# A change to a kernel

A Trainium2 kernel in raw Bass. Each change is traced through the code before it is run; then its result is given, and at the end why.

## The inputs

From the reference program:

~~~python
D_MODEL = 1024
BATCH = 1
SEQ = 256
DEPTH = 2
HEAD_DIM = 64
BRANCH_DIM = 512
CONV_CH = BRANCH_DIM
CONV_K = 3
ATT_HEADS = BRANCH_DIM // HEAD_DIM
ATT_DIM = ATT_HEADS * HEAD_DIM
RWKV_HEADS = BRANCH_DIM // HEAD_DIM
RWKV_DIM = RWKV_HEADS * HEAD_DIM
DECAY_LORA = 64
AAA_LORA = 64
GATE_LORA = 128
N_BRANCH = 3
MIX_DIM = CONV_CH + ATT_DIM + RWKV_DIM
MOBA_BLOCK = 256
MOBA_TOPK = 3
MOBA_Q_CHUNK = 32
ROPE_THETA = 10000.0
D_FF = 2816
N_EXPERTS = 8
EXPERT_TOPK = 2
MOE_ROWS = 256
LN_EPS = 1e-5
GN_EPS = 64e-5
DN_ALPHA = (2 * DEPTH) ** 0.25
DN_BETA = (8 * DEPTH) ** -0.25
N_DENSE = (DEPTH + 1) // 2
N_MOE = DEPTH // 2
IN_SPLITS = [CONV_CH] * 3 + [ATT_DIM] * 3 + [RWKV_DIM] * 3 + [DECAY_LORA, AAA_LORA, GATE_LORA] + [D_MODEL] * N_BRANCH
P_TOTAL = sum(IN_SPLITS)
SHIFT_DIM = 3 * RWKV_DIM + DECAY_LORA + AAA_LORA + GATE_LORA
kernel_name = "hybrid_conv_moba_rwkv7_deepnorm_moe"
_drawn_inputs = setup_inputs
def setup_inputs(seed: int = 0) -> dict:
    key = jax.random.key(seed)
    ks = jax.random.split(key, 32)
    n = lambda i, shape, s: jax.random.normal(ks[i], shape, jnp.float32) * s
    L = DEPTH
    return {
        "x": n(0, (BATCH, SEQ, D_MODEL), 1.0),
        "w_in": n(1, (L, D_MODEL, P_TOTAL), D_MODEL ** -0.5),
        "conv_w": n(2, (L, CONV_K, CONV_CH), CONV_K ** -0.5),
        "shift_mu": jax.random.uniform(ks[3], (L, SHIFT_DIM), jnp.float32),
        "decay_w0": jax.random.uniform(ks[4], (L, RWKV_DIM), jnp.float32, -4.0, 0.5),
        "decay_w2": n(5, (L, DECAY_LORA, RWKV_DIM), 0.1 * DECAY_LORA ** -0.5),
        "aaa_a0": n(6, (L, RWKV_DIM), 0.1),
        "aaa_w2": n(7, (L, AAA_LORA, RWKV_DIM), AAA_LORA ** -0.5),
        "gate_w2": n(8, (L, GATE_LORA, RWKV_DIM), GATE_LORA ** -0.5),
        "k_k": 1.0 + n(9, (L, RWKV_DIM), 0.1),
        "k_a": 1.0 + n(10, (L, RWKV_DIM), 0.1),
        "r_k": n(11, (L, RWKV_HEADS, HEAD_DIM), 0.1),
        "gn_g": 1.0 + n(12, (L, RWKV_DIM), 0.1),
        "gn_b": n(13, (L, RWKV_DIM), 0.02),
        "w_branch": n(14, (L, MIX_DIM, D_MODEL), BRANCH_DIM ** -0.5),
        "w_out": n(15, (L, D_MODEL, D_MODEL), D_MODEL ** -0.5 * DN_BETA),
        "ln1_g": 1.0 + n(16, (L, D_MODEL), 0.1),
        "ln1_b": n(17, (L, D_MODEL), 0.02),
        "ln2_g": 1.0 + n(18, (L, D_MODEL), 0.1),
        "ln2_b": n(19, (L, D_MODEL), 0.02),
        "ffn_w_gate": n(20, (N_DENSE, D_MODEL, D_FF), D_MODEL ** -0.5),
        "ffn_w_up": n(21, (N_DENSE, D_MODEL, D_FF), D_MODEL ** -0.5),
        "ffn_w_down": n(22, (N_DENSE, D_FF, D_MODEL), D_FF ** -0.5 * DN_BETA),
        "router_w": n(23, (N_MOE, D_MODEL, N_EXPERTS), D_MODEL ** -0.5),
        "moe_w_gate": n(24, (N_MOE, N_EXPERTS, D_MODEL, D_FF), D_MODEL ** -0.5),
        "moe_w_up": n(25, (N_MOE, N_EXPERTS, D_MODEL, D_FF), D_MODEL ** -0.5),
        "moe_w_down": n(26, (N_MOE, N_EXPERTS, D_FF, D_MODEL), D_FF ** -0.5 * DN_BETA),
    }
def setup_inputs(seed=0):
    import zlib
    import numpy as np
    out = dict(_drawn_inputs(seed))
    spreads = {}
    factors = {'decay_w2': 8.0, 'aaa_a0': 5.771, 'k_k': 8.0, 'k_a': 2.775, 'gn_g': 3.312, 'gn_b': 8.0}
    for name, (base, spread) in spreads.items():
        noise = np.random.default_rng([zlib.crc32(name.encode()), seed]).standard_normal(out[name].shape)
        drawn = base * np.exp(spread * noise) if base else spread * noise
        out[name] = __import__('jax').numpy.asarray(drawn.astype(out[name].dtype))
    for name, factor in factors.items():
        out[name] = (out[name] * factor).astype(out[name].dtype)
    return out
~~~

## The kernel

This version passes the check below. Parts that the changes do not touch are left out, as marked.

~~~python
import math
from contextlib import ExitStack
import numpy as np
import concourse.bass as bass
from concourse import mybir
F32 = mybir.dt.float32
F32R = mybir.dt.float32r
I32 = mybir.dt.int32
U32 = mybir.dt.uint32
ALU = mybir.AluOpType
ACT = mybir.ActivationFunctionType
AX = mybir.AxisListType
P = 128
T = 256
D = 1024
KD = D // P
NT = T // P
L = 2
HD = 64
BR = 512
# ... lines 21 to 23 left out
NE = 8
# ... lines 25 to 31 left out
C_ID, C_BLK, C_ROT, C_SI, C_LEV = 0, P, 2 * P, 3 * P, 5 * P
C_COS = C_LEV + LEVELS * P
C_SIN = C_COS + T
C_END = C_SIN + T
E_ONE, E_IOTA, E_I8, E_END = 0, P, 3 * P, 3 * P + NE
R_TOP, R_EXP, R_IDX, R_GATE, R_ONE, R_TWO, R_MASK, R_POS, R_SUM, R_END = 0, 8, 10, 12, 16, 24, 32, 40, 48, 56
PAR, NPAR = {}, 0
# ... lines 39 to 43 left out
SEGMENTS = (("lora", 4608, 1, 1), ("rkv", 3072, 6, 6), ("conv", 0, 6, 6), ("gate0", 4864, 4, 4), ("branch0", 0, 2, 4),
# ... lines 45 to 48 left out
MIX_UNITS = sum(s[2] for s in SEGMENTS)
MIX_JOBS = sum(s[3] for s in SEGMENTS)
# ... lines 51 to 56 left out
def layer_unit(l):
    return l * (MIX_UNITS + FFN_UNITS)
# ... lines 59 to 91 left out
def trunk(nc, x, x_t, w_in, w_branch, w_out, w2, gate_w2, par, const, const_att, const_moe, ln_gb,
          router, ffn_gate, ffn_up, ffn_down, moe_gate, moe_up, moe_down, out):
    ctx = ExitStack()
    with ctx:
        place = {"at": -(-nc.sbuf_base // 64) * 64}
        def sb_at(name, shape, offset, dt=F32):
            return nc.alloc_sbuf_tensor_at(name, shape, dt, offset=offset)
# ... lines 99 to 111 left out
        xtok = sb_at("xtok", [P, NT, D], xtok_at)
        cst = sb("cst", [P, C_END])
        prm = sb("prm", [P, L, NPAR])
        small = sb("small", [P, 128])
        w2_s = sb("w2_s", [P, 2, BR])
        gw2_s = sb("gw2_s", [P, BR])
        arena = place["at"]
        rkvl = sb("rkvl", [P, 14, T])
        share = sb("share", [P, 12, T])
        sgate = sb("sgate", [P, KD, T])
        t1, t2, t3, t4, t6, td = (sb(f"t_{n}", [P, 2, T]) for n in ("a", "r", "k", "g", "b", "d"))
        ar = sb("ar", [P, 4, 2, 2, P])
        sc_at = place["at"]
# ... lines 125 to 128 left out
        vtok = sb("vtok", [P, NT, 2 * P])
        bktok = sb("bktok", [P, 2, 2 * P])
        g_s = u_s = sb("gu_s", [P, 4, HD])
        s_s = sb("s_s", [P, 2, P])
        assert place["at"] <= nc.sbuf_usable_end, (place["at"], nc.sbuf_usable_end)
        end_of_sbuf = place["at"]
        dsh = sb_at("dsh", [P, 14, T], sc_at)
        place["at"] = sc_at
        qp = sb("qp", [P, 8, T])
        pr = sb("pr", [P, 8, 3, P])
        vatt = sb("vatt", [P, NT, BR])
        cat = sb("cat", [P, 3 * P])
        assert place["at"] <= end_of_sbuf
        place["at"] = arena
        xf = sb("xf", [P, KD, T])
        facc = sb("facc", [P, NT, D])
        y_sb = sb("y_sb", [P, D])
# ... lines 146 to 149 left out
        selgt = sb("selgt", [P, T])
        cmo = sb("cmo", [P, E_END])
        rt_s = sb("rt_s", [P, KD, NE])
        route = sb("route", [P, NT, R_END])
        idx = sb("idx", [P, NT, 8], U32)
        flag = sb("flag", [P, 2], I32)
        posm = sb("posm", [P, NT, NE])
        gsel = sb("gsel", [P, NT, NE])
        assert place["at"] <= sc_at
        gb = sb_at("gb", [P, 2, D], sc_at)
        W = [nc.alloc_psum_tensor(f"W{i}", [P, 512], F32) for i in range(3)]
        Y = [nc.alloc_psum_tensor(f"Y{i}", [P, 512], F32) for i in range(4)]
        E = nc.alloc_psum_tensor("E", [P, 512], F32)
        spill = nc.dram_tensor("x_spill", (T, D), F32, kind="Internal").ap()
        ident = cst[:, C_ID:C_ID + P]
# ... lines 165 to 176 left out
        S = {}
        def sem(name):
            if name not in S:
                S[name] = ctx.enter_context(nc.semaphore(name))
            return S[name]
# ... lines 182 to 190 left out
            def link(ins):
                n[0] += 1
                ins.then_inc(s, 1)
                eng.wait_ge(s, n[0])
# ... lines 195 to 197 left out
        def _(sp):
            def load(u, i, first, second):
                if u >= 3:
# ... lines 201 to 203 left out
                    sp.wait_ge(hi_done, split)
                    sp.wait_ge(lo_pool, split)
                    if u - 3 >= DVE_U0 or u == 3:
                        sp.wait_ge(lo_dve, split_dve)
                sp.dma_start(*first).then_inc(raw_full[u % 3], 16)
                sp.dma_start(*second).then_inc(raw_full[u % 3], 16)
# ... lines 210 to 213 left out
            def load_gate_up(u, i, wg, wu, row, col):
                d = raw[u % 3][:].rearrange("p (k c) -> p k c", k=KD)
                g, v = (w[bass.ds(row, D), bass.ds(col, P)].rearrange("(k p) c -> p k c", p=P) for w in (wg, wu))
# ... lines 217 to 222 left out
            def pair_loads(u, i, wg, wu, wd, row_in, row_hid):
                with sp.Fori(1, NPAIR) as j:
# ... lines 225 to 228 left out
            for k in range(4):
                c = slice(2 * k, 2 * k + 2)
                sp.dma_start(xf[:, c, :], x_t[:, c, :]).then_inc(sem(f"x_full{k}"), 16)
# ... lines 232 to 240 stand in the diff
                    elif kind.startswith("branch"):
                        for q in range(n):
                            load_rows(u + q, 0, w_branch[l, :, q * 512:(q + 1) * 512], where * BR, BT)
                    elif n % 3 == 0 and u >= 3:
                        with sp.Fori(0, n // 3) as i:
                            for s in range(3):
                                load_cols(u + s, i, w_in[l], where + 256 * s + 768 * i)
# ... lines 248 to 253 stand in the diff
                    load_gate_up(u + 1, 0, ffn_gate, ffn_up, 0, P)
                    pair_loads(u, 0, ffn_gate, ffn_up, ffn_down, 0, 0)
            def expert_loads(u):
                def first_pair(v, i, row):
                    load_gate_up(v, i, moe_gate, moe_up, row, 0)
                    load_gate_up(v + 1, i, moe_gate, moe_up, row, P)
                first_pair(u, 0, 0)
                with sp.Fori(0, NE - 1) as e:
                    pair_loads(u, NPAIR * e, moe_gate, moe_up, moe_down, D * e, DFF * e)
                    first_pair(u + 3, NPAIR * e + NPAIR - 1, D * e + D)
                pair_loads(u, NPAIR * (NE - 1), moe_gate, moe_up, moe_down, D * (NE - 1), DFF * (NE - 1))
            expert_loads(MOE_U0)
            sp.wait_ge(sem("flag_ready"), 1)
            with sp.If(sp.value_load(flag[0:1, 0:1], min_val=0, max_val=1)):
                expert_loads(END_U)
            for t in range(NT):
                sp.wait_ge(sem("out_ready"), t + 1)
                sp.dma_start(out[t * P:(t + 1) * P, :], xtok[:, t, :]).then_inc(sem("out_stored"), 16)
            sp.wait_ge(sem("out_stored"), 16 * NT)
        @block.tensor
        def _(pe):
# ... lines 275 to 330 left out
            def units(l, kind, a, b):
                u0, j0 = layer_unit(l) + UNIT0[kind], l * MIX_JOBS + JOB0[kind]
                if kind == "out":
                    for q in range(a, b):
                        out_unit(l, q, u0 + q).then_inc(w_used, 1)
# ... lines 336 to 341 left out
            def transpose(out_ap, in_ap):
                return nc.tensor.transpose(out_ap, in_ap, ident)
# ... lines 344 to 348 left out
            def lora_w(l, p):
                n = 2 * l + p
                if n == 0:
                    pe.wait_ge(sem("cst_full"), 16)
                if p == 0:
                    pe.wait_ge(sem("w2_full"), 16 * (l + 1))
# ... lines 355 to 456 left out
            def finish(l, p):
# ... lines 458 to 461 left out
                pe.wait_ge(sem("gw2_full"), 16 * (l + 1))
# ... lines 463 to 516 left out
                            last.then_inc(sem("xnt_done"), 1)
# ... lines 518 to 552 left out
            def first_pair(u, i, g, nt, fresh=None):
                gate_up(u, i, (0, 2 * g), nt, fresh)
                gate_up(u + 1, i, (1, 2 * g + 1), nt)
# ... lines 556 to 562 left out
            def middle_pairs(u, i, g, nt, n=None, follow=False):
                if n is None:
                    pair(u, i, g, nt, 1)
                    with pe.Fori(2, NPAIR) as j:
                        pair(u, i, g, nt, j)
                    return
                pair(u, i, g, nt, 1, lambda: pe.wait_ge(sem("facc_ready"), n + 1))
                with pe.Fori(2, NPAIR // 2) as j:
                    pair(u, i, g, nt, j)
                if follow:
                    pe.wait_ge(sem("sel_ready"), n + 2)
                    select_rows(0)
                with pe.Fori(NPAIR // 2, NPAIR - 1) as j:
                    pair(u, i, g, nt, j)
                if follow:
                    select_rows(1)
                pair(u, i, g, nt, NPAIR - 1)
# ... lines 580 to 594 left out
            def experts(u, g, q):
# ... lines 596 to 612 left out
                first_pair(u, 0, g, 1)
                with pe.Fori(0, NE - 1) as e:
                    expert(e, True)
                expert(NE - 1, False)
# ... lines 617 to 619 left out
            for l in range(L):
                for name, *args in TIMELINE:
                    if name in handlers:
                        handlers[name](l, *args)
                norm_transposes(2 * l)
                if l == 0:
                    first_pair(MIX_UNITS, 0, 0, NT, 1)
                    middle_pairs(MIX_UNITS, 0, 0, NT)
# ... lines 628 to 638 stand in the diff
            nc.tensor.matmul(Y[0][:, 32:40], strict, m0, start=True, stop=True)
            nc.tensor.matmul(Y[0][:, 40:48], ones, m0, start=True, stop=False)
            nc.tensor.matmul(Y[0][:, 40:48], strict, m1, start=False, stop=True)
            nc.tensor.matmul(Y[0][:, 48:56], ones, m0, start=True, stop=False)
            nc.tensor.matmul(Y[0][:, 48:56], ones, m1, start=False, stop=True).then_inc(sem("place_done"), 1)
            pe.wait_ge(sem("xtok_ready"), 3)
            experts(MOE_U0, NPAIR, 0)
            with pe.If(pe.value_load(flag[0:1, 0:1], min_val=0, max_val=1)):
                experts(END_U, NPAIR * (NE + 1), NE)
        @block.scalar
        def _(act):
            link = chained(act, "act_chain")
            A = nc.scalar.activation
            def split_hi(u, i=0):
                act.wait_ge(raw_full[u % 3], UD * (u // 3 + 1 + i))
                if u >= 3:
                    act.wait_ge(w_used, u - 2 + 3 * i)
                A(w_hi[u % 3][:], raw[u % 3][:], ACT.Copy).then_inc(hi_done, 1)
            def out_of_bank(kind, q, u, j):
                act.wait_ge(w_used, u + 1)
                dst = {"lora": rkvl[:, 12:14, :], "rkv": rkvl[:, 2 * q:2 * q + 2, :], "conv": share[:, 2 * q:2 * q + 2, :],
                       "qkv": share[:, 2 * q:2 * q + 2, :]}.get(kind, sgate[:, (2 * q) % KD:(2 * q) % KD + 2, :])
                A(dst, tiles(W[j % 3][:]), ACT.Sigmoid if kind.startswith("gate") else ACT.Copy)\
                    .then_inc(bank_free[j % 3], 1)
            def units(l, kind, a, b):
                u0, j0 = layer_unit(l) + UNIT0[kind], l * MIX_JOBS + JOB0[kind]
                if kind == "qkv":
                    act.wait_ge(sem("o_hi_ready"), 3 * l + 1)
                    act.wait_ge(sem("o_lo_ready"), 3 * l + 1)
                if kind in ("gate1", "gate2"):
                    wait_jobs(act, l * MIX_JOBS + JOB0[f"branch{int(kind[-1]) - 1}"] + 4)
                if kind == "out" or kind.startswith("branch"):
                    for q in range(a, b):
# ... lines 672 to 679 stand in the diff
                A(rkvl[:, 13, :], rkvl[:, 13, :], ACT.Sigmoid).then_inc(sem("lora_in_ready"), 1)
            def rate_w(l, p):
                n = 2 * l + p
                act.wait_ge(sem("lora_done"), 2 * n + 1)
                if n == 0:
                    act.wait_ge(sem("prm_full"), 16)
                if n:
                    act.wait_ge(sem("decayed_ready"), n)
                for m in range(2):
                    last = A(t1[:, m, :], tiles(E[:])[:, m, :], ACT.Sigmoid, bias=par_col(l, "w0", 2 * p + m))
                last.then_inc(sem("rate_w_ready"), 1)
            def rate_a(l, p):
                act.wait_ge(sem("lora_done"), 2 * (2 * l + p) + 2)
                for m in range(2):
                    last = A(t4[:, m, :], tiles(E[:])[:, m, :], ACT.Sigmoid, bias=par_col(l, "a0", 2 * p + m))
                last.then_inc(sem("rates_ready"), 1)
            def exps(l, p):
                n = 2 * l + p
                act.wait_ge(sem("decay_ready"), n + 1)
                A(t1[:], t1[:], ACT.Exp, scale=-KAPPA)
                A(t3[:], t2[:], ACT.Exp, scale=KAPPA).then_inc(sem("act_t3"), 1)
                act.wait_ge(sem("act_t3"), n + 1)
                A(t2[:], t2[:], ACT.Exp, scale=-KAPPA)
                A(state_decay[p], state_decay[p], ACT.Exp, scale=-KAPPA).then_inc(sem("exp_ready"), 1)
            def knorm(l, p):
                act.wait_ge(sem("ss_done"), 2 * l + p + 1)
                A(td[:].rearrange("p m t -> p (m t)"), E[:], ACT.Sqrt).then_inc(sem("knorm_ready"), 1)
            def tok(l, p):
                act.wait_ge(sem("tok_done"), 2 * l + p + 1)
                A(vtok[:].rearrange("p c v -> p (c v)"), E[:], ACT.Copy)
                A(bktok[:].rearrange("p c v -> p (c v)"), Y[0][:], ACT.Copy).then_inc(sem("tok_ready"), 1)
            def copy_x(n, v):
                at = 2 * (LEVELS - 1) * n + 2 * v
                for c in range(NT):
                    act.wait_ge(sem("x_done"), at + c + 1)
                    A(xm[:, 4 * c:4 * c + 4, :], tiles(Y[c][:], 4), ACT.Copy).then_inc(sem("x_ready"), 1)
            def invert(l, p):
                copy_x(2 * l + p, 0)
            def level(l, p, v):
                n = 2 * l + p
                at = 2 * (LEVELS - 1) * n + 2 * (v - 1)
                for c in range(NT):
                    act.wait_ge(sem("mx_done"), at + c + 1)
                    A(mt[:, 4 * c:4 * c + 4, :], tiles(Y[c][:], 4), ACT.Copy).then_inc(sem("mx_ready"), 1)
# ... lines 724 to 730 left out
            def heads(l):
                act.wait_ge(sem("pass_done"), 2 * l + 2)
                act.dma_start(cat[:], const_att).then_inc(sem("cat_full"), 16)
                if l == 0:
                    act.dma_start(w2_s[:], w2[1]).then_inc(sem("w2_full"), 16)
                    act.dma_start(gw2_s[:], gate_w2[1]).then_inc(sem("gw2_full"), 16)
# ... lines 737 to 753 left out
            def probs_t(l):
                for h in range(8):
                    act.wait_ge(sem("pt_done"), 8 * l + h + 1)
                    A(pr[:, h, :, :].rearrange("p s q -> p (s q)"), Y[h % 3][:, 0:3 * P], ACT.Copy).then_inc(sem("pt_ready"), 1)
            def att_out(l):
                act.wait_ge(w_used, layer_unit(l) + UNIT0["branch1"] + 2)
                act.wait_ge(sem("att_done"), 2 * l + 1)
                A(o_hi[:, 0:2, :], tiles(E[:]), ACT.Copy).then_inc(sem("o_half_ready"), 1)
                act.wait_ge(sem("att_done"), 2 * l + 2)
                A(o_hi[:, 2:4, :], tiles(Y[3][:]), ACT.Copy).then_inc(sem("o_hi_ready"), 1)
                act.wait_ge(sem("o_lo_ready"), 3 * l + 3)
                act.dma_start(gb[:], ln_gb[2 * l]).then_inc(sem("gb_full"), 16)
            def osplit(l, b):
                src = share if b == 0 else rkvl
# ... lines 768 to 771 left out
                act.wait_ge(w_used, layer_unit(l) + (UNIT0["branch0"] + 2 if b else 0))
                A(o_hi[:], src[:, 0:BT, :], ACT.Copy).then_inc(sem("o_hi_ready"), 1)
            def msplit(l, half):
                for q in (2 * half, 2 * half + 1):
                    act.wait_ge(sem("gated"), 8 * l + 4 + q + 1)
                    c = slice(2 * q, 2 * q + 2)
                    A(x_hi[:, c, :], merged[:, c, :], ACT.Copy).then_inc(sem("mhi_ready"), 1)
# ... lines 779 to 782 left out
                if l:
                    act.wait_ge(sem("spilled"), 16)
                act.dma_start(xtok[:], (spill if l else x).rearrange("(n p) d -> p n d", p=P)).then_inc(sem("xres_full"), 16)
                if l:
                    act.dma_start(cmo[:], const_moe).then_inc(sem("cmo_full"), 16)
                    act.dma_start(rt_s[:], router).then_inc(sem("cmo_full"), 16)
            def ln_scale(m):
                for t in range(NT):
                    act.wait_ge(sem("ln_var_ready"), NT * m + t + 1)
                    A(small[:, 50 + t:51 + t], small[:, 81 + 2 * t:82 + 2 * t], ACT.Sqrt, bias=small[:, 9:10])\
                        .then_inc(sem("ln_sd_ready"), 1)
            def ln_split(m):
                for k in range(4):
                    act.wait_ge(sem("xf_ready"), 4 * m + k + 1)
                    A(x_hi[:, 2 * k:2 * k + 2, :], xf[:, 2 * k:2 * k + 2, :], ACT.Copy).then_inc(sem("x_hi_ready"), 1)
            def silu(f, nt, used):
# ... lines 799 to 801 left out
                    act.wait_ge(sem("hid_ready"), f - 1)
                A(sil[:, odd, 0:nt, :], tiles(W[odd][:])[:, 0:nt, 0:P], ACT.Silu).then_inc(sem("silu_ready"), 1)
            def hid_hi(g, nt, used):
# ... lines 805 to 812 stand in the diff
            def pair(u, i, g, nt, j, ahead):
                v, w = u + 3 * (i + j - 1), i + j - 1
                split_hi(u + 4, w)
                silu((0, 2 * (g + j)), nt, v + 3)
                hid_hi(g + j - 1, nt, v + 2)
                split_hi(u + 5, w)
                silu((1, 2 * (g + j) + 1), nt, v + 4)
                if ahead:
                    split_hi(u + 6, w)
            def middle_pairs(u, i, g, nt, ahead=True):
                with act.Fori(1, NPAIR if ahead else NPAIR - 1) as j:
                    pair(u, i, g, nt, j, True)
                if not ahead:
                    pair(u, i, g, nt, NPAIR - 1, False)
            def rows_hi(n):
                act.wait_ge(sem("rows_done"), 2 * n + 2)
                for s in range(2):
                    last = A(x_hi[:, 4 * s:4 * s + 4, 0:P], tiles(Y[2 + s][:], 4), ACT.Copy)
                last.then_inc(sem("rows_hi"), 1)
            def last_down(u, i, g, nt, ahead=True, n=None):
# ... lines 833 to 836 left out
                if ahead and n is not None:
                    rows_hi(n + 1)
                if ahead:
                    split_hi(u + 4, i + NPAIR - 1)
            def experts(u, g, q, cold):
                def expert(e, follow):
                    n = q + e
                    middle_pairs(u, NPAIR * e, g + NPAIR * e, 1, follow)
                    last_down(u, NPAIR * e, g + NPAIR * e, 1, follow, n)
                    act.wait_ge(w_used, u + FFN_UNITS * (e + 1))
                    for h in range(2):
                        last = A(y_sb[:, h * 512:(h + 1) * 512], Y[h][:], ACT.Copy)
                    last.then_inc(sem("yrows_ready"), 1)
                    if follow:
                        first_pair(u + FFN_UNITS, NPAIR * e, g + NPAIR * e + NPAIR, 1)
                if cold:
                    split_hi(u)
                    split_hi(u + 1)
                rows_hi(q)
                first_pair(u, 0, g, 1)
# ... lines 857 to 892 stand in the diff
            act.dma_start(gb[:], ln_gb[3]).then_inc(sem("gb_full"), 16)
            experts(MOE_U0, NPAIR, 0, False)
            act.wait_ge(sem("flag_ready"), 1)
            with act.If(act.value_load(flag[0:1, 0:1], min_val=0, max_val=1)):
                experts(END_U, NPAIR * (NE + 1), NE, True)
            ln_scale(3)
        @block.gpsimd
        def _(pool):
            link = chained(pool, "pool_chain")
            def split_lo(u, i=0):
                pool.wait_ge(hi_done, u + 1 + 3 * i)
                c = slice(UN - POOL_MOE if u >= DVE_U0 or u == 0 else 0, UN)
                nc.gpsimd.tensor_tensor(w_lo[u % 3][:, c], raw[u % 3][:, c], w_hi[u % 3][:, c].bitcast(F32), ALU.subtract)\
                    .then_inc(lo_pool, 1)
# ... lines 907 to 921 stand in the diff
                        split_lo(u + 4 + s, i + j - 1)
                if ahead:
# ... lines 924 to 927 left out
            def experts(u, cold):
                for s in range(0 if cold else 2, 4):
                    split_lo(u + s)
                with pool.Fori(0, NE - 1) as e:
# ... lines 932 to 934 left out
                ffn(u, NPAIR * (NE - 1), False)
            nc.gpsimd.memset(small[:], 0.0).then_inc(sem("pool_zero"), 1)
            pool.wait_ge(sem("pool_zero"), 1)
            link(nc.gpsimd.memset(small[:, 8:9], GN_EPS))
            nc.gpsimd.memset(small[:, 9:10], LN_EPS).then_inc(sem("eps_ready"), 1)
            split_lo(0)
            split_lo(1)
            nc.gpsimd.memset(ar[:], 0.0).then_inc(sem("ar_zero"), 1)
            for l in range(L):
# ... lines 944 to 955 stand in the diff
                experts(END_U, True)
        @block.vector
        def _(dve):
# ... lines 959 to 963 left out
            def split_lo(u, i=0):
                dve.wait_ge(hi_done, u + 1 + 3 * i)
                c = slice(0, UN - POOL_MOE)
                V.tensor_tensor(w_lo[u % 3][:, c], raw[u % 3][:, c], w_hi[u % 3][:, c].bitcast(F32), ALU.subtract)\
                    .then_inc(lo_dve, 1)
            def units(l, kind, a, b):
                u0, j0 = layer_unit(l) + UNIT0[kind], l * MIX_JOBS + JOB0[kind]
                for q in range(a, b):
                    if u0 + q + 2 >= DVE_U0:
                        split_lo(u0 + q + 2)
                    if kind.startswith("branch"):
                        gate_unit(l, int(kind[-1]), q, u0 + q, j0 + 2 * q)
            def gate_unit(l, b, q, u, j):
                if q == 0:
                    wait_jobs(dve, l * MIX_JOBS + JOB0[f"branch{b}"])
                    if b == 0 and l:
                        dve.wait_ge(sem("spilled"), 16)
# ... lines 981 to 993 left out
            def shift(l, q):
                wait_jobs(dve, l * MIX_JOBS + (JOB0["lora"] if q == 6 else JOB0["rkv"] + q) + 1)
# ... lines 996 to 1062 left out
            def decayed(l, p):
# ... lines 1064 to 1067 left out
                for s, src in ((0, t1), (1, t2)):
                    for h in range(2):
                        rows = slice(h * HD, (h + 1) * HD)
                        last = V.tensor_copy(arv[rows, :, h, :, s, :], src[rows].rearrange("p m (c t) -> p m c t", c=NT))
# ... lines 1072 to 1075 left out
                mark(V.tensor_tensor(rkvl[:, 2 * p:2 * p + 2, :], tiles(Y[3][:]), rkvl[:, 8 + 2 * p:10 + 2 * p, :], ALU.mult),
                     "bonus_ready", n + 1)
            def mask_level(n, v, c):
                return V.tensor_tensor(mt[:, 4 * c:4 * c + 4, :], sc[:, 4 * c:4 * c + 4, 0, :], level_mask(v), ALU.mult)
            def scores(l, p):
                n = 2 * l + p
                si = cst[:, C_SI:C_SI + 2 * P].unsqueeze(1).to_broadcast([P, 2, 2 * P])
                for u in range(8):
                    dve.wait_ge(sem("score_done"), 8 * n + u + 1)
                    mark(V.tensor_tensor(sc[:, u].rearrange("p (b s) t -> p b (s t)", b=2), tiles(Y[(1 + u) % 4][:]), si, ALU.mult),
                         "score_ready", 8 * n + u + 1)
            def invert(l, p):
                n = 2 * l + p
                for c in range(NT):
                    link(mask_level(n, 0, c))
                    mark(V.tensor_tensor(xt[:, 4 * c:4 * c + 4, :], mt[:, 4 * c:4 * c + 4, :],
                                         ident.unsqueeze(1).to_broadcast([P, 4, P]), ALU.add),
# ... lines 1093 to 1095 left out
            def level(l, p, v):
                n = 2 * l + p
                for c in range(NT):
                    dve.wait_ge(sem("dxt_done"), 2 * (LEVELS - 1) * n + 2 * (v - 1) + c + 1)
                    mark(V.tensor_tensor(xt[:, 4 * c:4 * c + 4, :], xt[:, 4 * c:4 * c + 4, :], tiles(Y[2 + c][:], 4), ALU.add),
# ... lines 1101 to 1132 left out
            def rope(l, s):
                src = share[:, 2 * s:2 * s + 2, :]
# ... lines 1135 to 1169 left out
            def osplit(l, b):
                dve.wait_ge(sem("o_hi_ready"), 3 * l + b + 1)
                V.tensor_tensor(o_lo[:], (rkvl if b else share)[:, 0:BT, :], o_hi[:].bitcast(F32), ALU.subtract)\
                    .then_inc(sem("o_lo_ready"), 1)
            def msplit(l, half):
                for q in (2 * half, 2 * half + 1):
                    dve.wait_ge(sem("mhi_ready"), 4 * l + q + 1)
                    c = slice(2 * q, 2 * q + 2)
                    V.tensor_tensor(x_lo[:, c, :], merged[:, c, :], x_hi[:, c, :].bitcast(F32), ALU.subtract)\
                        .then_inc(sem("mlo_ready"), 1)
            def layer_norm(m, src, added=None, used=0):
                def moments(t, h):
                    if added and h == 0:
# ... lines 1183 to 1186 left out
                    part = src[:, t, h * 512:(h + 1) * 512]
                    if added:
                        link(V.scalar_tensor_tensor(part, part, ALPHA, added(t, h), ALU.mult, ALU.add))
                    link(V.bn_stats(small[:, 56 + 12 * t + 6 * h:62 + 12 * t + 6 * h], part))
# ... lines 1191 to 1197 stand in the diff
                                         small[:, 54 + t:55 + t], ALU.subtract, ALU.mult), "xn_ready", NT * m + t + 1)
                moments(0, 0)
                moments(0, 1)
# ... lines 1201 to 1204 left out
            def feature_major(m, l, which):
                def lo(k):
                    dve.wait_ge(sem("x_hi_ready"), 4 * (m + 1) + k + 1)
                    c = slice(2 * k, 2 * k + 2)
                    V.tensor_tensor(x_lo[:, c, :], xf[:, c, :], x_hi[:, c, :].bitcast(F32), ALU.subtract)\
                        .then_inc(sem("x_lo_ready"), 1)
                split = m < 2
                for k in range(4):
                    dve.wait_ge(sem("xnt_done"), 4 * m + k + 1)
                    for kk in (2 * k, 2 * k + 1):
                        last = V.tensor_scalar(xf[:, kk, :], tiles(NB[k][:])[:, kk % 2, :], par_col(l, f"ln{which}_g", kk),
                                               par_col(l, f"ln{which}_b", kk), ALU.mult, ALU.add)
# ... lines 1217 to 1228 left out
            def hid_lo(g, nt):
                dve.wait_ge(sem("hhi_ready"), g + 1)
                V.tensor_tensor(o_lo[:, 0:2, 0:nt * P], tiles(W[2][:])[:, :, 0:nt * P],
                                o_hi[:, 0:2, 0:nt * P].bitcast(F32), ALU.subtract).then_inc(sem("hlo_ready"), 1)
# ... lines 1233 to 1235 left out
            def first_pair(u, i, g, nt):
                expert_lo(u + 2, i, nt)
                hidden((0, 2 * g), nt, g)
                expert_lo(u + 3, i, nt)
                hidden((1, 2 * g + 1), nt, g)
# ... lines 1241 to 1248 left out
            def middle_pairs(u, i, g, nt, ahead=True, e=None, choose=None):
                start = 1
                if e is not None:
                    pair(u, i, g, nt, 1, True)
                    choose(e, ahead)
                    start = 2
                with dve.Fori(start, NPAIR if ahead else NPAIR - 1) as j:
                    pair(u, i, g, nt, j, True)
                if not ahead:
                    pair(u, i, g, nt, NPAIR - 1, False)
            def rows_lo(n):
                dve.wait_ge(sem("rows_hi"), n + 1)
                for s in range(2):
                    c = slice(4 * s, 4 * s + 4)
                    last = V.tensor_tensor(x_lo[:, c, 0:P], tiles(Y[2 + s][:], 4), x_hi[:, c, 0:P].bitcast(F32), ALU.subtract)
                last.then_inc(sem("rows_ready"), 1)
            def last_down(u, i, g, nt, ahead=True, n=None):
                hid_lo(g + NPAIR - 1, nt)
                if ahead and n is not None:
                    rows_lo(n + 1)
                if ahead:
                    expert_lo(u + 4, i + NPAIR - 1, nt)
            def routing():
                dve.wait_ge(sem("logits_done"), 1)
                i8 = cmo[:, E_I8:E_I8 + NE].unsqueeze(1).to_broadcast([P, NT, NE])
                def cols(a, n=NE):
                    return route[:, :, a:a + n]
# ... lines 1276 to 1285 stand in the diff
                V.tensor_tensor(cols(R_ONE), i8, each(R_IDX), ALU.is_equal)
                link(V.tensor_tensor(cols(R_TWO), i8, each(R_IDX + 1), ALU.is_equal))
                mark(V.tensor_tensor(cols(R_MASK), cols(R_ONE), cols(R_TWO), ALU.add), "mask_ready", 1)
                dve.wait_ge(sem("gexp_ready"), 1)
                link(V.tensor_scalar(cols(R_GATE, 1), cols(R_EXP, 1), 1.0, None, ALU.add))
                link(V.reciprocal(cols(R_GATE, 1), cols(R_GATE, 1)))
# ... lines 1292 to 1294 left out
                V.tensor_tensor(gsel[:], cols(R_ONE), cols(R_TWO), ALU.add)
                dve.wait_ge(sem("place_done"), 1)
                place = Y[0][:, 32:48].rearrange("p (t e) -> p t e", t=NT)
                link(V.scalar_tensor_tensor(cols(R_POS), place, 1.0, cols(R_MASK), ALU.add, ALU.mult))
                link(V.tensor_scalar(posm[:], cols(R_POS), -1.0, None, ALU.add))
                link(V.reduce_max(small[:, 48:49], Y[0][:, 48:56], AX.X))
                mark(V.tensor_scalar(flag[:, 0:1], small[:, 48:49], P + 0.5, None, ALU.is_gt), "flag_ready", 1)
            def experts(u, g, q, chunk, cold):
# ... lines 1303 to 1330 left out
                if not cold:
                    dve.wait_ge(sem("xtok_ready"), 3)
# ... lines 1333 to 1344 left out
            dve.wait_ge(sem("prm_full"), 16)
            handlers = {"units": units, "shift": shift, "conv": conv, "decay": decay, "ksq": ksq, "kk": kk, "prep": prep,
                        "decayed": decayed, "bonus": bonus, "scores": scores, "invert": invert, "level": level, "chain": chain,
                        "finish": finish, "rope": rope, "heads": heads, "att_scores": att_scores, "softmax": softmax,
                        "att_out": att_out, "osplit": osplit, "msplit": msplit}
            for l in range(L):
                for name, *args in TIMELINE:
                    if name in handlers:
                        handlers[name](l, *args)
                dve.wait_ge(sem("xres_full"), 16 * (l + 1))
                layer_norm(2 * l, xtok, lambda t, h: Y[2 * t + h][:], layer_unit(l) + MIX_UNITS)
                feature_major(2 * l, l, 1)
                if l == 0:
                    first_pair(MIX_UNITS, 0, 0, NT)
                    middle_pairs(MIX_UNITS, 0, 0, NT)
                    last_down(MIX_UNITS, 0, 0, NT)
                    dve.wait_ge(sem("xtok_ready"), 1)
                    layer_norm(1, xtok, lambda t, h: Y[2 * t + h][:], layer_unit(1))
                    feature_major(1, 0, 2)
            routing()
            experts(MOE_U0, NPAIR, 0, 0, False)
# ... lines 1366 to 1376 stand in the diff
    levels = [((i >> v) % 2 == 0) & ((j >> v) == (i >> v) + 1) for v in range(LEVELS)]
    general = np.concatenate([i == j, (i // HD) == (j // HD), rot, i < j, i <= j] + levels, 1)
    half = HD // 2
    inv = np.float32(10000.0) ** (-np.arange(half, dtype=np.float32) / np.float32(half))
    ang = (np.arange(T, dtype=np.float32)[None, :] * inv[:, None]).astype(np.float32)
# ... lines 1382 to 1385 left out
    moe = np.concatenate([np.ones((P, P)), row, row[:, :NE]], 1)
    return [np.ascontiguousarray(c, dtype=np.float32) for c in (general, att, moe)]
def kernel(**inputs):
# ... lines 1389 to 1394 left out
    par = np.concatenate([columns(v) for v in (
        a["shift_mu"], a["decay_w0"], a["aaa_a0"], a["k_k"], a["k_a"], a["r_k"], a["gn_g"], a["gn_b"],
        conv[:, 0], conv[:, 1], conv[:, 2], a["ln1_g"], a["ln1_b"], a["ln2_g"], a["ln2_b"])], 2).transpose(1, 0, 2)
    w2 = np.zeros((L, P, 2, BR), np.float32)
# ... lines 1399 to 1418 left out
~~~

## The check

Each version is built for the chip and then run in the instruction-level simulator with its race detector on. The run must end, and the outputs must be finite and agree with the reference within bounds. A version can fail by a data race, a semaphore race, a deadlock, NaN or inf, wrong values, a read of memory that it has not written, or a refusal by the build. The simulator fills memory that was never written with NaN and refuses most reads of bytes that still belong to an earlier tile.

## Change 1, to the kernel above

~~~diff
--- before.py
+++ after.py
@@ -232,9 +232,6 @@
             for l in range(L):
                 for kind, where, n, _ in SEGMENTS:
                     u = layer_unit(l) + UNIT0[kind]
-                    if l == 0 and kind == "rkv":
-                        sp.dma_start(prm[:], par).then_inc(sem("prm_full"), 16)
-                        sp.dma_start(cst[:], const).then_inc(sem("cst_full"), 16)
                     if kind == "out":
                         for q in range(n):
                             load_rows(u + q, 0, w_out[l], 256 * q)
@@ -248,6 +245,9 @@
                     else:
                         for q in range(n):
                             load_cols(u + q, 0, w_in[l], where + 256 * q)
+                            if u + q == 1:
+                                sp.dma_start(prm[:], par).then_inc(sem("prm_full"), 16)
+                                sp.dma_start(cst[:], const).then_inc(sem("cst_full"), 16)
                 u = layer_unit(l) + MIX_UNITS
                 if l == 0:
                     load_gate_up(u, 0, ffn_gate, ffn_up, 0, 0)
@@ -628,11 +628,14 @@
                     last_down(MIX_UNITS, 0, 0, NT)
                     norm_transposes(1)
             pe.wait_ge(sem("cmo_full"), 32)
-            pe.wait_ge(sem("xf_ready"), 12)
+            for k in range(KD):
+                if k % 2 == 0:
+                    pe.wait_ge(sem("xf_ready"), 9 + k // 2)
+                last = nc.tensor.matmul(Y[0][0:NE, 0:T], rt_s[:, k, :], xf[:, k, :], start=k == 0, stop=k == KD - 1)
+            last.then_inc(sem("router_done"), 1)
+            pe.wait_ge(sem("router_ready"), 1)
             for t in range(NT):
-                for k in range(KD):
-                    last = nc.tensor.matmul(Y[0][:, t * NE:(t + 1) * NE], xf[:, k, t * P:(t + 1) * P], rt_s[:, k, :],
-                                            start=k == 0, stop=k == KD - 1)
+                last = nc.tensor.transpose(Y[1][:, t * NE:(t + 1) * NE], selgt[0:NE, t * P:(t + 1) * P], ident[0:NE, 0:NE])
             last.then_inc(sem("logits_done"), 1)
             pe.wait_ge(sem("mask_ready"), 1)
             ones, m0, m1 = cmo[:, E_ONE:E_ONE + P], route[:, 0, R_MASK:R_MASK + NE], route[:, 1, R_MASK:R_MASK + NE]
@@ -672,8 +675,13 @@
                         split_hi(u0 + q + 2)
                     return
                 for q in range(a, b):
-                    split_hi(u0 + q + 2)
+                    if kind != "lora" or l == 0:
+                        split_hi(u0 + q + 2)
                     out_of_bank(kind, q, u0 + q, j0 + q)
+            def spill_stream(l):
+                if l:
+                    act.wait_ge(sem("xtok_ready"), 2)
+                    act.dma_start(spill.rearrange("(n p) d -> p n d", p=P), xtok[:]).then_inc(sem("spilled"), 16)
             def lora_in(l):
                 act.wait_ge(sem("lora_shifted"), l + 1)
                 link(A(rkvl[0:64, 12, :], rkvl[0:64, 12, :], ACT.Tanh))
@@ -805,8 +813,9 @@
                 act.wait_ge(sem("ht_done"), g + 1)
                 act.wait_ge(w_used, used)
                 A(o_hi[:, 0:2, 0:nt * P], tiles(W[2][:])[:, :, 0:nt * P], ACT.Copy).then_inc(sem("hhi_ready"), 1)
-            def first_pair(u, i, g, nt):
-                split_hi(u + 2, i)
+            def first_pair(u, i, g, nt, ahead=False):
+                if not ahead:
+                    split_hi(u + 2, i)
                 silu((0, 2 * g), nt, u + 1 + 3 * i)
                 split_hi(u + 3, i)
                 silu((1, 2 * g + 1), nt, u + 2 + 3 * i)
@@ -857,36 +866,37 @@
                 with act.Fori(0, NE - 1) as e:
                     expert(e, True)
                 expert(NE - 1, False)
-            act.dma_start(w2_s[:], w2[0]).then_inc(sem("w2_full"), 16)
-            act.dma_start(gw2_s[:], gate_w2[0]).then_inc(sem("gw2_full"), 16)
             act.wait_ge(sem("eps_ready"), 1)
             for k in range(4):
                 c = slice(2 * k, 2 * k + 2)
                 act.wait_ge(sem(f"x_full{k}"), 16)
                 A(x_hi[:, c, :], xf[:, c, :], ACT.Copy).then_inc(sem("x_hi_ready"), 1)
+            act.dma_start(w2_s[:], w2[0]).then_inc(sem("w2_full"), 16)
+            act.dma_start(gw2_s[:], gate_w2[0]).then_inc(sem("gw2_full"), 16)
             split_hi(0)
             split_hi(1)
             handlers = {"units": units, "lora_in": lora_in, "rate_w": rate_w, "rate_a": rate_a, "exps": exps,
                         "knorm": knorm, "tok": tok, "invert": invert, "level": level, "finish": finish,
                         "heads": heads, "softmax": softmax, "probs_t": probs_t, "att_out": att_out,
-                        "osplit": osplit, "msplit": msplit}
+                        "osplit": osplit, "msplit": msplit, "spill": spill_stream}
             for l in range(L):
                 for name, *args in TIMELINE:
                     if name in handlers:
                         handlers[name](l, *args)
                 ln_scale(2 * l)
                 if l == 0:
+                    split_hi(MIX_UNITS + 2)
                     ln_split(0)
+                    first_pair(MIX_UNITS, 0, 0, NT, True)
+                    middle_pairs(MIX_UNITS, 0, 0, NT)
                     act.wait_ge(sem("xtok_ready"), 1)
                     act.dma_start(gb[:], ln_gb[1]).then_inc(sem("gb_full"), 16)
-                    first_pair(MIX_UNITS, 0, 0, NT)
-                    middle_pairs(MIX_UNITS, 0, 0, NT)
                     last_down(MIX_UNITS, 0, 0, NT)
                     ln_scale(1)
+                    split_hi(layer_unit(1) + 2)
                     ln_split(1)
-                    act.wait_ge(sem("xtok_ready"), 2)
-                    act.dma_start(spill.rearrange("(n p) d -> p n d", p=P), xtok[:]).then_inc(sem("spilled"), 16)
-            act.wait_ge(sem("logits_done"), 1)
+            act.wait_ge(sem("router_done"), 1)
+            A(selgt[0:NE, :], Y[0][0:NE, 0:T], ACT.Copy).then_inc(sem("router_ready"), 1)
             act.wait_ge(sem("top_ready"), 1)
             A(route[:, :, R_EXP:R_EXP + 1], route[:, :, R_EXP:R_EXP + 1], ACT.Exp).then_inc(sem("gexp_ready"), 1)
             act.wait_ge(sem("xtok_ready"), 3)
@@ -907,15 +917,15 @@
             def units(l, kind, a, b):
                 for q in range(a, b):
                     split_lo(layer_unit(l) + UNIT0[kind] + q + 2)
-            def scale_xtok(m):
+            def scale_xtok(m, t):
                 pool.wait_ge(sem("gb_full"), 16 * (m + 1))
                 pool.wait_ge(sem("xnt_done"), 4 * (m + 1))
-                for s, op in ((0, ALU.mult), (1, ALU.add)):
-                    for t in range(NT):
-                        last = nc.gpsimd.tensor_tensor(xtok[:, t, :], xtok[:, t, :], gb[:, s, :], op)
-                        if s == 0 or t == 0:
-                            link(last)
-                last.then_inc(sem("xtok_ready"), 1)
+                link(nc.gpsimd.tensor_tensor(xtok[:, t, :], xtok[:, t, :], gb[:, 0, :], ALU.mult))
+                last = nc.gpsimd.tensor_tensor(xtok[:, t, :], xtok[:, t, :], gb[:, 1, :], ALU.add)
+                if t == NT - 1:
+                    last.then_inc(sem("xtok_ready"), 1)
+                else:
+                    link(last)
             def ffn(u, i, ahead=True):
                 with pool.Fori(1, NPAIR if ahead else NPAIR - 1) as j:
                     for s in range(3):
@@ -944,12 +954,19 @@
                 for name, *args in TIMELINE:
                     if name == "units":
                         units(l, *args)
-                scale_xtok(2 * l)
+                        if l and args[0] == "lora":
+                            scale_xtok(1, 0)
+                        if l and args[:2] == ["rkv", 0]:
+                            scale_xtok(1, 1)
                 if l == 0:
                     split_lo(MIX_UNITS + 2)
+                    scale_xtok(0, 0)
                     split_lo(MIX_UNITS + 3)
+                    scale_xtok(0, 1)
                     ffn(MIX_UNITS, 0)
-                    scale_xtok(1)
+                else:
+                    scale_xtok(2, 0)
+                    scale_xtok(2, 1)
             experts(MOE_U0, False)
             pool.wait_ge(sem("flag_ready"), 1)
             with pool.If(pool.value_load(flag[0:1, 0:1], min_val=0, max_val=1)):
@@ -1191,7 +1208,18 @@
                     if h:
                         mark(V.bn_aggr(small[:, 80 + 2 * t:82 + 2 * t], small[:, 56 + 12 * t:68 + 12 * t]),
                              "ln_var_ready", NT * m + t + 1)
+                def finish_out(t):
+                    x_t = xtok[:, t, :]
+                    link(V.scalar_tensor_tensor(x_t, src[:, t, :], small[:, 80 + 2 * t:81 + 2 * t], gb[:, 0, :],
+                                                ALU.subtract, ALU.mult))
+                    dve.wait_ge(sem("ln_sd_ready"), NT * m + t + 1)
+                    link(V.reciprocal(small[:, 54 + t:55 + t], small[:, 50 + t:51 + t]))
+                    V.scalar_tensor_tensor(x_t, x_t, small[:, 54 + t:55 + t], gb[:, 1, :], ALU.mult, ALU.add)\
+                        .then_inc(sem("out_ready"), 1)
                 def normalise(t):
+                    if not added:
+                        finish_out(t)
+                        return
                     dve.wait_ge(sem("ln_sd_ready"), NT * m + t + 1)
                     link(V.reciprocal(small[:, 54 + t:55 + t], small[:, 50 + t:51 + t]))
                     mark(V.tensor_scalar(xtok[:, t, :], src[:, t, :], small[:, 80 + 2 * t:81 + 2 * t],
@@ -1276,10 +1304,10 @@
                 def each(a):
                     return cols(a, 1).to_broadcast([P, NT, NE])
                 for t in range(NT):
-                    last = V.max(route[:, t, R_TOP:R_TOP + 8], Y[0][:, t * NE:(t + 1) * NE])
+                    last = V.max(route[:, t, R_TOP:R_TOP + 8], Y[1][:, t * NE:(t + 1) * NE])
                 link(last)
                 for t in range(NT):
-                    last = V.max_index(idx[:, t, :], route[:, t, R_TOP:R_TOP + 8], Y[0][:, t * NE:(t + 1) * NE])
+                    last = V.max_index(idx[:, t, :], route[:, t, R_TOP:R_TOP + 8], Y[1][:, t * NE:(t + 1) * NE])
                 V.tensor_tensor(cols(R_EXP, 1), cols(R_TOP + 1, 1), cols(R_TOP, 1), ALU.subtract).then_inc(sem("top_ready"), 1)
                 dve.wait_ge(sem("top_ready"), 1)
                 link(V.tensor_copy(cols(R_IDX, 2), idx[:, :, 0:2]))
@@ -1366,11 +1394,8 @@
             with dve.If(dve.value_load(flag[0:1, 0:1], min_val=0, max_val=1)):
                 experts(END_U, NPAIR * (NE + 1), NE, 1, True)
             link(V.engine_nop())
+            dve.wait_ge(sem("gb_full"), 64)
             layer_norm(3, facc)
-            dve.wait_ge(sem("gb_full"), 64)
-            for t in range(NT):
-                link(V.tensor_tensor(xtok[:, t, :], xtok[:, t, :], gb[:, 0, :], ALU.mult))
-                V.tensor_tensor(xtok[:, t, :], xtok[:, t, :], gb[:, 1, :], ALU.add).then_inc(sem("out_ready"), 1)
 def constants():
     i, j = np.arange(P)[:, None], np.arange(P)[None, :]
     rot = np.where((j % HD < HD // 2) & (i == j + HD // 2), -1.0, 0.0) + np.where((j % HD >= HD // 2) & (i == j - HD // 2), 1.0, 0.0)
~~~

### Trace

1. The diff, hunk by hunk.
- SP: the `prm`/`cst` loads move to just after unit 1's load.
- PE: the router becomes `[8, 256]` in `Y[0]`, with waits `xf_ready` 9..12. Two transposes of `selgt` into `Y[1]` follow. New semaphores are `router_done` and `router_ready`.
- ACT `units`: no `split_hi` for layer 1 lora. A new `spill_stream` is added.
- ACT `first_pair`: gains `ahead`.
- ACT main: the w2/gw2 DMAs move later, `"spill": spill_stream` is added, splits move ahead of `ln_split`, the gb DMA moves after `middle_pairs`, and the direct spill DMA is removed. A copy to `selgt` is added.
- Pool: `scale_xtok(m, t)` works per half. The m=1 halves move into layer 1's timeline.
- DVE: `finish_out` replaces the tail multiply and add, `routing` reads `Y[1]`, and the `gb_full` 64 wait moves up.

2. SP hunk. The `SEGMENTS` list has lora with 1 unit, then rkv with 6. For l=0, rkv starts at u=1, so `u >= 3` is false and the plain loop runs; `u + q == 1` holds at q=0. In layer 1 every unit number is far above 1. Both DMAs are issued exactly once. Units 0 and 1 skip the `if u >= 3` waits, so nothing blocks the loads. Consumers still wait `prm_full` 16 and `cst_full` 16.

3. Router shapes. lhsT is `rt_s[:, k, :]` `[128, 8]` and rhs is `xf[:, k, :]` `[128, 256]`. The output is `[8, 256]`, 1024 bytes of one 2 KiB bank. k=0 waits 9, k=2 waits 10, k=4 waits 11 and k=6 waits 12; the counts 4+4+4 agree. Could `Y[0]` still be read by the norm? `layer_norm` comes ahead of `feature_major` on DVE, so the first `xf_ready` of m=2 is after those reads. Whether a later `NB[k]` is `Y[0]` is decided by a left-out line, and that remains open.

4. Transposes. The input `selgt[0:8, 128 columns]` with `ident[0:8, 0:8]` gives `[128, 8]` at columns 0:8 and 8:16 of `Y[1]`. ACT writes partitions 0:8 of `selgt` after `router_done`, and PE waits `router_ready` 1. DVE waits `logits_done` 1 before `V.max` on `Y[1]`. The placement matmuls write `Y[0]` only after `mask_ready`, hence after ACT's read. The Trainium skill's PSUM page requires engines to be kept apart by bank and quadrant, and these waits do that.

5. ACT split order. `last_down` ends with `split_hi(u + 4, i + NPAIR - 1)`, which is unit `layer_unit(1) + 1`. The next is the new `split_hi(layer_unit(1) + 2)`, and the lora exception removes its duplicate. For layer 0, `split_hi(MIX_UNITS + 2)` pairs with `first_pair(..., True)`. Each `hi_done` number keeps its meaning. Their `w_used` needs are met after `ln_scale`, since the norm reads the finished sums.

6. Pool m=0. `scale_xtok(0, 0)` waits `gb_full` 16, issued in `att_out(0)`, and `xnt_done` 4. Neither needs a later Pool instruction. ACT's wait on `xtok_ready` 1 after `middle_pairs` is met by `scale_xtok(0, 1)`, which comes before `ffn`. No cycle arises there.

7. Output. `finish_out` forms (facc − mean)·g, then ·rstd + b, which is algebraically the old result. `gb_full` reaches 64 through `ln_gb[0]`, `[1]`, `[2]` and `[3]`. Each dependent pair is linked, and `out_ready` rises twice for SP.

8. The spill. Removed:
`act.dma_start(spill.rearrange(...), xtok[:]).then_inc(sem("spilled"), 16)`.
The same increment now lives only in `spill_stream`, called only if some `TIMELINE` entry is named "spill": `if name in handlers: handlers[name](l, *args)`. Does such an entry exist? `TIMELINE` is in left-out lines, and no hunk touches it; the first hunk starts at line 232. In the passing kernel the ACT and DVE handler tables have no "spill", Pool acts only on `name == "units"`, and SP walks `SEGMENTS`. Only PE's table is unseen, and PE has no DMA to issue there. An entry with that name would have served no visible engine before the change, so the new handler most likely has no call.

9. Consequence without a call. Nothing increments `spilled`. DVE in layer 1 reaches `gate_unit` with b=0, q=0: `if b == 0 and l: dve.wait_ge(sem("spilled"), 16)`. The value stays 0. ACT's later `act.wait_ge(sem("spilled"), 16)` ahead of the `xtok` reload stays shut as well. DVE then stops, the bank and split handshakes stop behind it, and the run never ends.

10. If the entry exists, where may it stand? `spill_stream` waits `xtok_ready` 2, raised by `scale_xtok(1, 1)` after Pool's `split_lo(layer_unit(1) + 3)` for rkv 0. That needs ACT's `split_hi` of the same unit, inside ACT's own rkv 0 entry. The call must follow that entry, or both engines block.

11. The removed `xtok_ready` 2 wait also ordered `gb` use. `gb` is `[P, 2, D]` at `sc_at`, 8192 bytes, and `dsh` `[P, 14, T]` shares that start, so slots 0..7 overlap. Earlier every layer 1 `out_of_bank` followed Pool's `gb` reads in `scale_xtok(1)`. Now rkv 0 is evacuated before `xtok_ready` 2, and `shift(1, 0)` waits only the job count. If that shift writes `dsh` slots 0 and 1 (body left out), it can overlap Pool reading `gb`. This is a possible race behind an unseen line.

12. Weighing. Steps 2 to 7 show sound counts and shapes, bar the unseen `NB`. The strongest printed evidence is that the sole producer of `spilled` has moved behind a timeline name that no shown engine used and no hunk adds. On that reading the stall is certain on every schedule. The `gb`/`dsh` overlap is a second, less certain risk. The forecast is a hang in layer 1 at the `spilled` wait.

Verdict before the run: it deadlocks (chance of passing: 30 in 100).

### Result

The version failed with a data race.

~~~text
RaceCondition: Single-core race (core 0)
WRITE(dsh_87) without proper synchronization with prior op READ(gb_107) which is Pool instruction #94, but this WRITE is only synchronized with Pool instructions through #89.
Prior Instruction I-10524 :  PL TensorTensor wait:S[xnt_done]>=8 out=[dt.float32@xtok_63_set+1024:[[2048, 128], [1, 1024]]] in=[dt.float32@xtok_63_set+1024:[[2048, 128], [1, 1024]], dt.float32@gb_107_set:[[2048, 128], [1, 1024]]] op=AluOpType.mult  update:S[pool_chain]++1
Current Instruction I-11581 : DVE TensorTensor wait:S[bank_free2]>=15 out=[dt.float32@dsh_87_set+1:[[3584, 128], [256, 2], [1, 255]]] in=[dt.float32@rkvl_69_set:[[3584, 128], [256, 2], [1, 255]], dt.float32@rkvl_69_set+1:[[3584, 128], [256, 2], [1, 255]]] op=AluOpType.subtract  update:S[dve_chain]++1
~~~

## Trying a fix

Step 11 found this: `WRITE(dsh_87)` is `shift(1, 0)`, and `READ(gb_107)`, Pool #94, is the multiply in `scale_xtok(1, 1)`. The DVE is synchronised only through #89. The repair must make layer 1's rkv shifts wait for `xtok_ready` 2, keeping the Pool interleaving.

~~~diff
--- before.py
+++ after.py
@@ -1010,4 +1010,6 @@
                              "gated", 8 * l + 4 * (b - 1) + 2 * q + h + 1)
             def shift(l, q):
+                if l and q != 6:
+                    dve.wait_ge(sem("xtok_ready"), 2)
                 wait_jobs(dve, l * MIX_JOBS + (JOB0["lora"] if q == 6 else JOB0["rkv"] + q) + 1)
                 c = slice(2 * q, 2 * q + 2)
~~~

Count 2 comes from the last linked Pool instruction of `scale_xtok(1, 1)`, so both `gb` halves are read before any `dsh` write there. The lora shift, likely slots 12 and 13 beyond `gb`, stays free for `lora_in`. Pool raises the count after rkv 0's splits, which likely precede the shift in `TIMELINE`, so no cycle is expected. The remaining risks are a missing `spill` entry or another hidden overlap. Chance of passing: 82 in 100.

The patched version passed the check.

The run confirms the missing order, an entry that raises `spilled`, and no cycle from the wait; nothing was run on a chip. This is a cure: the Pool interleaving stays, but layer 1's rkv shifts no longer overlap the second half. The forecast's "last linked Pool instruction" is wrong: for `t == NT - 1` the add is not linked and raises `xtok_ready` itself. The lora shift's `dsh` write and the `TIMELINE` order lie in left-out lines, so the forecast only inferred them. By the `c` that the patch prints, rkv shifts 4 and 5 would write slots 8 to 11, beyond `gb`.

## Why change 1 failed

The deciding rule, stated in the Trainium skill's architecture overview, is that engines run in parallel and are ordered only by semaphores. Before the change, Pool ran `scale_xtok(1)` ahead of layer 1, and ACT waited for `xtok_ready` 2 before any layer 1 `out_of_bank`; DVE's wait for the evacuated bank inherited that order. Without that order, Pool on real hardware could multiply by shift data.

The trace in hindsight. Step 8 went wrong: "so the new handler most likely has no call". It inferred the content of an unprinted table from handlers that ignore that name. Step 9 holds only for the case without a call, and step 12 took that case as its forecast of a hang. The patched version keeps `"spill": spill_stream`, does not edit `TIMELINE`, and ends. So `spilled` is raised and the entry exists. The predicted stall is in neither version.

Step 11 had the real pair, but step 12 ranked it below the stall. The printed code supported more. `dsh` has the same `[P, 14, T]` shape as `rkvl`, and `shift` opens with a wait for the job alone. Pool's `["rkv", 0]` test puts the second half's `gb` reads after the `split_lo` calls of that entry, and no printed line on the path from ACT's evacuation to DVE waits for `xtok_ready` 2. The write itself, the body of `wait_jobs` and the `TIMELINE` order rested on left-out lines.

To carry over. When an engine's work is moved or a wait is removed, list every buffer that the work reads or writes, under every name that covers any of its bytes, and check that each conflicting access on another engine is still ordered against it, by its own wait or by one that it inherits.
